# A change to a kernel

A Trainium2 kernel in raw Bass. Each change is traced through the code before it is run; then its result is given, and at the end why.

## The inputs

From the reference program:

~~~python
D_MODEL = 1024
BATCH = 1
SEQ = 128
DEPTH = 2
DEC_BATCH = 1
DEC_SEQ = 256
PAST_LEN = 128
GRID_W = 64
N_HEADS = 8
N_KV_HEADS = 4
HEAD_DIM = 64
KV_GROUP = N_HEADS // N_KV_HEADS
ROPE_THETA = 10000.0
Q_BLOCK = 128
ATTN_Q_W = N_HEADS * HEAD_DIM
ATTN_KV_W = N_KV_HEADS * HEAD_DIM
GMLP_GROUPS = 4
GMLP_CHUNK = 128
GMLP_GROUP_W = 128
GMLP_W = GMLP_GROUPS * GMLP_GROUP_W
DN_HEADS = 4
DN_DK = 128
DN_DV = 128
DN_W = DN_HEADS * DN_DV
DN_CHUNK = 64
CONV_K = 5
N_DIR = 2
N_BRANCH = 3
BRANCH_W = 512
IN_SIZES = (ATTN_Q_W, ATTN_KV_W, ATTN_KV_W, GMLP_W, GMLP_W, 3 * DN_W, N_DIR * DN_HEADS, N_DIR * DN_HEADS, DN_W, N_BRANCH * D_MODEL)
IN_W = sum(IN_SIZES)
FFN_DIM = 2816
N_EXPERTS = 8
TOP_K = 2
EXPERT_DIM = 1408
N_MOD = 6
EPS = 1e-6
kernel_name = 'hybrid_diffusion_prefix_trunk_step'
~~~

The reference program's inputs, by name, type and shape:

~~~text
x_prompt: float32 [1, 128, 1024]
x_sample: float32 [1, 256, 1024]
cache_attn_k: float32 [1, 2, 128, 4, 64]
cache_attn_v: float32 [1, 2, 128, 4, 64]
state_delta: float32 [1, 2, 2, 4, 128, 128]
c: float32 [1, 1024]
c_ctx: float32 [1024]
ada_w: float32 [2, 1024, 6144]
ada_b: float32 [2, 6144]
norms: float32 [2, 4, 1024]
w_in: float32 [2, 1024, 7184]
qk_norm: float32 [2, 2, 64]
gmlp_norm: float32 [2, 512]
gmlp_ws: float32 [2, 4, 128, 128]
gmlp_bs: float32 [2, 4, 128]
dn_conv: float32 [2, 5, 1536]
dn_a_log: float32 [2, 2, 4]
dn_dt_bias: float32 [2, 2, 4]
dn_norm: float32 [2, 128]
w_branch: float32 [2, 3, 512, 1024]
w_out: float32 [2, 1024, 1024]
ffn_w_gate: float32 [1, 1024, 2816]
ffn_w_up: float32 [1, 1024, 2816]
ffn_w_down: float32 [1, 2816, 1024]
moe_router: float32 [1, 1024, 8]
moe_w_gate: float32 [1, 8, 1024, 1408]
moe_w_up: float32 [1, 8, 1024, 1408]
moe_w_down: float32 [1, 8, 1408, 1024]
~~~

## The kernel

This version passes the check below. Parts that the changes do not touch are left out, as marked.

~~~python
import math
from contextlib import ExitStack
import numpy as np
# ... lines 4 to 9 stand in the diff
ALU = mybir.AluOpType
ACT = mybir.ActivationFunctionType
AX = mybir.AxisListType
P = 128
D = 1024
KT = D // P
DEPTH = 2
CTX, LAT = 128, 256
TOK = CTX + LAT
# ... lines 19 to 21 left out
DNH, DK = 4, 128
CHUNK = 64
CONV_K = 5
FFN = 2816
NE, ED = 8, 1408
EPS = 1e-6
TOP_K, SLOTS = 2, P
NI = 1 + (TOP_K * TOK + (NE - 1) * (SLOTS - 1)) // SLOTS + 1
MIN_ITEMS = TOP_K * TOK // SLOTS
FG, FE = FFN // P, ED // P
C_QA, C_KA, C_U, C_V, C_DN, C_BA, C_Z, C_GATE = 0, 512, 1024, 1536, 2048, 3584, 3600, 4112
NSLOT = 4
SLOT = 4096
CROW = CTX + LAT + 4 * (CONV_K // 2)
COUT = CROW - (CONV_K - 1)
LAT0 = CTX + 4
SEG = ((0, 0, CTX), (1, CTX, TOK))
T_QKV, T_BA, T_A, T_UV, T_G, T_Z = 0, 12, 15, 21, 27, 51
N_PROJ = 54
LEVELS = (1, 2, 4, 8, 16, 32)
ADA_FIRST = (0, 1, 2, 3)
# ... lines 43 to 46 left out
PER = dict(proj_mm=N_PROJ, proj_ev=N_PROJ, sq=4, stat=4, root=4, rinv=4, xn=2, h_a=8, h_v=8, x_new=2,
# ... lines 48 to 55 left out
           br_mm=8, br_ev=8, wo_mm=8, wo_ev=8)
TILE = ((0, 0), (1, 2), (2, 1))
TCOL = (0, LAT0, LAT0 + P)
def constants():
    i, j = np.arange(P)[:, None], np.arange(P)[None, :]
    same = (i // CHUNK) == (j // CHUNK)
    parts = [np.eye(P), (i >= j) & same, (i <= j) & same, same, np.ones((P, P))]
# ... lines 63 to 72 left out
    parts.append(np.tile([EPS, DK * EPS, 1.0], (P, 1)))
    parts.append(np.tile(np.arange(NE), (P, 1)))
# ... lines 75 to 78 left out
    parts += [i <= j, np.tile(np.arange(P) + 1.0, (P, 1)), np.tile((e[None] < e[:, None]).reshape(1, -1), (P, 1)),
# ... lines 80 to 85 left out
def build(nc, cst_d, x_prompt, x_sample, cache_k, cache_v, state_in, c, c_ctx, ada_w, ada_b, norms, w_in, qk_norm,
          gmlp_norm, gmlp_ws, gmlp_bs, dn_conv, dn_a_log, dn_dt_bias, dn_norm, w_branch, w_out, ffn_g, ffn_u, ffn_d,
          router, moe_g, moe_u, moe_d, xpark, y_prompt, y_sample, new_k, new_v, new_s):
    ctx = ExitStack()
    with ctx:
        def sb(name, n, dt=F32):
# ... lines 92 to 104 stand in the diff
        modv = sb("modv", DEPTH * 96)
        sm = sb("small", 768)
        def v3(ap, a):
            return ap.rearrange("p (a b) -> p a b", a=a)
        hT, xT = v3(H[:, :], KT), v3(RX[:, 0:KT * TOK], KT)
        yT = v3(RX[:, 3072:6144], KT)
        sqT, sqP = v3(GT[:, 0:3072], KT), v3(CV[:, 0:3072], KT)
        gates = v3(GT[:, :], 24)
        pre = v3(GT[:, 0:12 * CROW], 12)
        dsq = v3(GT[:, 12 * CROW:12 * CROW + 8 * COUT], 8)
        cv = v3(CV[:, :], 12)
# ... lines 116 to 142 left out
        gsc = GT[:, 7168:7680]
        rt = [GT[:, 384 * i:384 * (i + 1)].rearrange("p (h a q) -> p h a q", h=12, a=2) for i in range(4)]
        def dn(d, i):
            return v3(RX[:, (9 * d + i) * 512:(9 * d + i + 1) * 512], DNH)
        B_M, B_QK, B_QEG, B_MT, B_T, B_U, B_W, B_VU, B_KW = range(9)
        B_CT, B_KD, B_VN = B_M, B_MT, B_T
        state = RX[:, 9216:10240].rearrange("p (d h e) -> p d h e", d=2, h=DNH)
        osum = v3(OT[:, 3072:4608], NT)
        zs = v3(CV[:, 0:1536], NT)
# ... lines 152 to 158 stand in the diff
            assert m_off[0] <= 9216
            return GT[:, m_off[0] - n:m_off[0]]
        ehid, xg = v3(gt(FE * SLOTS), FE), v3(gt(KT * SLOTS), KT)
        ytok, scatT = gt(D), gt(TOK)
# ... lines 163 to 166 left out
        before, item = v3(route[:, 2 * P:2 * P + NE * NE], NE), route[:, 2 * P + NE * NE:NROUTE]
# ... lines 168 to 193 left out
        oh0, oh1, comb = (v3(small(24), NT) for _ in range(3))
        baw = OT[:, 4224:4352]
        dngain = sb("dngain", DK)
        rs = sb("rstd", TOK)
        rtw = sb("routerw", KT * NE)
        B = [ctx.enter_context(nc.psum_tensor(f"bank{i}", [P, 512], F32)) for i in range(8)]
# ... lines 200 to 210 stand in the diff
        def wait(eng, name, layer, n):
            if PER[name] * layer + n > 0:
                eng.wait_ge(S[name], PER[name] * layer + n)
        def linker(eng, step):
            n = [0]
            def link(ins):
                n[0] += 1
                ins.then_inc(step, 1)
                eng.wait_ge(step, n[0])
            return link
        WIN = [C_DN, C_DN + 512, C_DN + 1024, C_QA, C_KA, C_U, C_V] + [C_GATE + 512 * i for i in range(6)] + [C_Z]
        WIN_END = [4, 8, 12, T_A + 3, T_A + 6, T_UV + 3, T_UV + 6] + [T_G + 4 * (i + 1) for i in range(6)] + [T_Z + 3]
        FF_GU, FF_DN = 11, 8
        order = [("ada", n) for n in ADA_FIRST]
        for layer, at in enumerate(ADA_AT):
# ... lines 226 to 232 stand in the diff
        WIN = [C_DN, C_DN + 512, C_DN + 1024, C_QA, C_KA, C_U, C_V] + [C_GATE + 512 * i for i in range(6)] + [C_Z]
        WIN_END = [4, 8, 12, T_A + 3, T_A + 6, T_UV + 3, T_UV + 6] + [T_G + 4 * (i + 1) for i in range(6)] + [T_Z + 3]
        def at_ring(*key):
            return order.index(key)
        def slot(unit):
            return unit % NSLOT
        def wslot(unit, k, n):
# ... lines 240 to 248 stand in the diff
            k = slot(U_MOE + j % M_SLOT)
            return ring[:, k * SLOT:(k + 1) * SLOT]
        def m_dmas(j):
            return 2 if j < M_GU else 1
        def m_sem(j):
            return ots_full if j % M_SLOT == M_SLOT - 1 else s_slot[slot(U_MOE + j % M_SLOT)]
        def m_full(j, i):
            s = j % M_SLOT
            at_start = 0 if s == M_SLOT - 1 else full(U_MOE + s - NSLOT)
            here = m_dmas(s) + (m_dmas(s + M_SLOT) if j >= M_SLOT else 0)
            return 16 * (m_dmas(s) + m_dmas(s + M_SLOT)) * i + at_start + 16 * here
        block = ctx.enter_context(nc.Block())
        @block.sync
# ... lines 262 to 285 stand in the diff
            sp.dma_start(xtok[:, 1:3], x_sample[0].rearrange("(t p) n -> p t n", p=P)).then_inc(x_in, 16)
            for u, (kind, *at) in enumerate(order):
                if u == 1:
                    sp.wait_ge(rows_in, 96)
                if kind == "w" and at[1] == 4:
# ... lines 291 to 297 stand in the diff
                elif kind == "w":
                    layer, i = at
                    if i < 14:
                        load(u, wslot(u, KT, 512), w_in[layer, :, WIN[i]:WIN[i] + 512].rearrange("(k p) n -> p k n", p=P))
                    elif i < 18:
                        n0 = 256 * (i - 14)
                        src = w_branch[layer, :, :, n0:n0 + 256].rearrange("b (k p) n -> p (b k) n", p=P)
                        load(u, wslot(u, 12, 256), src)
# ... lines 306 to 311 stand in the diff
                    load(u, d[:, 0], ffn_g[0, :, n0:n0 + 256].rearrange("(k p) n -> p k n", p=P))
                    load(u, d[:, 1], ffn_u[0, :, n0:n0 + 256].rearrange("(k p) n -> p k n", p=P))
                else:
                    n0 = P * (at[0] - FF_GU)
                    load(u, wslot(u, FG, P), ffn_d[0, :, n0:n0 + P].rearrange("(k p) n -> p k n", p=P))
            def moe_load(e, j):
                ex = slice(0, 1) if e is None else bass.ds(e, 1)
                if j < M_GU:
                    n = 256 if j < M_GU - 1 else P
                    d = m_place(j)[:, 0:16 * n].rearrange("p (g k n) -> p g k n", g=2, k=KT)
                    for g, w in enumerate((moe_g, moe_u)):
                        src = w[0, ex, :, 256 * j:256 * j + n].rearrange("a (k p) n -> p (a k) n", p=P)
                        sp.dma_start(d[:, g], src).then_inc(m_sem(j), 16)
                else:
                    n0 = 256 * (j - M_GU)
# ... lines 327 to 333 stand in the diff
            for j in range(M_SLOT, M_GU + M_DN):
                sp.wait_ge(mg_mm, j - M_SLOT + 1)
                moe_load(None, j)
            sp.wait_ge(tbl_ok, 1)
            n_items = sp.value_load(table[0:1, NI:NI + 1], min_val=MIN_ITEMS, max_val=NI - 1)
            with sp.Fori(1, n_items) as i:
                e = sp.value_load(table[0:1, bass.ds(i, 1)], min_val=0, max_val=NE - 1)
                for j in range(M_GU + M_DN):
                    if j == 0:
                        sp.wait_ge(mg_mm, M_GU * i)
                    elif j < M_SLOT:
                        sp.wait_ge(dn_mm, M_DN * i + (j - M_DN))
                    else:
                        sp.wait_ge(mg_mm, M_GU * i + (j - M_SLOT + 1))
                    sp.sem_inc(sp_turn, 1)
                    moe_load(e, j)
            for t in range(NT):
                sp.wait_ge(xo_ev, 2 * t + 2)
                dst = y_prompt[0] if t == 0 else y_sample[0, (t - 1) * P:t * P, :]
                sp.dma_start(dst, v3(GT[:, 0:3072], NT)[:, t]).then_inc(y_out, 16)
            sp.wait_ge(y_out, 16 * NT)
        @block.gpsimd
        def _(pool):
# ... lines 357 to 367 left out
            pool.dma_start(RX[:, 6144:6144 + NMASK], cst_d[:, NRES:NRES + NMASK]).then_inc(mask_in, 16)
            for layer in range(DEPTH):
                wait(pool, "x_new", layer, 0)
                for dst, src in ((v3(baw, KT), w_in[layer, :, C_BA:C_BA + 16].rearrange("(k p) n -> p k n", p=P)),
# ... lines 372 to 376 left out
                    pool.dma_start(dst, src).then_inc(lw_in, 16)
# ... lines 378 to 383 left out
                pool.dma_start(new_k[0, layer].rearrange("t h d -> t (h d)"), qkv[:, 0, 512:768]).then_inc(kv_out, 16)
                pool.dma_start(new_v[0, layer].rearrange("t h d -> t (h d)"), qkv[:, 0, 768:1024]).then_inc(kv_out, 16)
                pool.wait_ge(kv_out, 32 * (layer + 1))
# ... lines 387 to 392 left out
                for pair in range(3):
# ... lines 394 to 423 left out
                    if pair == 0:
                        wait(pool, "s_st", layer, 4)
                        for d in range(2):
                            pool.dma_start(new_s[0, layer, d].rearrange("h k e -> k h e"), state[:, d]).then_inc(st_out, 16)
                        pool.wait_ge(st_out, 32 * (layer + 1))
                        for d in range(2):
                            pool.dma_start(state[:, d], state_in[0, layer, d].rearrange("h k e -> k h e")).then_inc(st_in, 16)
# ... lines 431 to 433 left out
                pool.dma_start(xT, xpark.rearrange("p (k n) -> p k n", k=KT)).then_inc(unparked, 16)
            wait(pool, "br_ev", 1, 8)
            pool.dma_start(route, cst_d[:, NRES + NMASK:NCST]).then_inc(route_in, 16)
            pool.wait_ge(unparked, 16 * DEPTH)
            pool.wait_ge(kv_out, 32 * DEPTH)
            pool.wait_ge(st_out, 32 * DEPTH)
        @block.tensor
        def _(pe):
            mm = nc.tensor.matmul
            def tr(out, in_):
                return nc.tensor.transpose(out, in_, ident)
            def arrived(unit):
                pe.wait_ge(s_slot[slot(unit)], full(unit))
# ... lines 447 to 458 left out
            def ada_row(n, k, b):
                u = at_ring("ada", n)
                if k == 0:
                    arrived(u)
                    if n >= 2:
                        pe.wait_ge(ada_cp, n - 1)
                last = mm(B[b + n % 2][0:2, :], scT[:, :, k], wslot(u, KT, 512)[:, k], start=k == 0, stop=k == KT - 1)
                if k == KT - 1:
                    last.then_inc(ada_mm, 1)
            def ada_turn(n, b, buf):
                pe.wait_ge(ada_ev, n + 1)
# ... lines 470 to 483 stand in the diff
                    last = mm(B[2][:, 0:TOK], ones, sq[:, k], start=k == 0, stop=k == KT - 1)
                last.then_inc(S["stat"], 1)
            def bank_free(layer, n):
                wait(pe, "proj_ev", layer, n - 1)
            def feature_tile(layer, n, unit, m):
                bank_free(layer, n)
                w = wslot(unit, KT, 512)
                for k in range(KT):
                    last = mm(B[n % 2][:, 0:TOK], w[:, k, m * P:(m + 1) * P], hT[:, k], start=k == 0, stop=k == KT - 1)
                last.then_inc(S["proj_mm"], 1)
            def token_tiles(layer, n, unit):
                arrived(unit)
                w = wslot(unit, KT, 512)
                for t in range(NT):
# ... lines 498 to 500 left out
                    last.then_inc(S["proj_mm"], 1)
            for layer in range(DEPTH):
                at = ADA_AT[layer]
                def unit(i):
                    return at_ring("w", layer, i)
# ... lines 506 to 514 left out
                wait(pe, "h_a", layer, 4)
                wait(pe, "h_v", layer, 4)
# ... lines 517 to 521 left out
                for t in range(NT):
# ... lines 523 to 526 left out
                    last.then_inc(S["proj_mm"], 1)
# ... lines 528 to 530 left out
                wait(pe, "dsq", layer, 1)
                for j in range(8):
                    if j >= 2:
                        wait(pe, "droot", layer, j - 1)
                    mm(B[2 + j % 2][:, 0:COUT], ones, dsq[:, j], start=True, stop=True).then_inc(S["dst"], 1)
# ... lines 536 to 634 left out
                for pair in range(3):
# ... lines 636 to 690 left out
                    for step in range(2):
                        for d in range(2):
# ... lines 693 to 699 left out
                            elif pair == 1:
                                pe.wait_ge(st_in, 32 * (layer + 1))
# ... lines 702 to 737 left out
                for m in range(8):
# ... lines 739 to 749 left out
                    last.then_inc(S["br_mm"], 1)
                wait(pe, "br_ev", layer, 8)
                for m in range(8):
                    if m % 4 == 0:
                        arrived(unit(18 + m // 4))
                    if m >= 2:
                        wait(pe, "wo_ev", layer, m - 1)
                    w = wslot(unit(18 + m // 4), KT, 512)
                    for k in range(KT):
# ... lines 759 to 800 stand in the diff
                        for k in range(KT):
                            last = mm(B[6][:, NE * t:NE * (t + 1)], hT[:, k, t * P:(t + 1) * P], v3(rtw[:, :], KT)[:, k],
                                      start=k == 0, stop=k == KT - 1)
                    last.then_inc(rl_mm, 1)
                    for n in range(2 * NT):
                        t, half = divmod(n, 2)
                        for k in range(4):
                            last = tr(B[H_BANK[n]][:, k * P:(k + 1) * P], hT[:, 4 * half + k, t * P:(t + 1) * P])
                        last.then_inc(ht_mm, 1)
                    pe.wait_ge(rl_ok, 1)
                    pe.wait_ge(route_in, 16)
# ... lines 812 to 816 left out
                    last.then_inc(rk_mm, 1)
# ... lines 818 to 824 left out
                    def scatter(i):
                        pe.wait_ge(yt_ok, 2 * i + 2)
                        pe.wait_ge(wt_ev, i + 1)
                        for m in range(KT):
                            pe.wait_ge(sc_ad, KT * i + (m if m else 1))
                            mm(B[6 + m % 2][:, 0:TOK], ytok[:, m * P:(m + 1) * P], scatT, start=True, stop=True).then_inc(sc_mm, 1)
                    pe.wait_ge(ht_ev, 2 * NT)
# ... lines 832 to 834 left out
                    with pe.Fori(0, n_items) as i:
# ... lines 836 to 858 left out
                        for j in range(M_DN):
                            pe.wait_ge(m_sem(M_GU + j), m_full(M_GU + j, i))
                            w = m_place(M_GU + j)[:, 0:FE * 256].rearrange("p (k n) -> p k n", k=FE)
                            for k in range(FE):
                                last = mm(B[2 + j // 2][:, 256 * (j % 2):256 * (j % 2 + 1)], ehid[:, k], w[:, k], start=k == 0,
                                          stop=k == FE - 1)
# ... lines 865 to 871 stand in the diff
                    for k in range(4):
                        last = tr(B[2 + 2 * t + half][:, k * P:(k + 1) * P], xT[:, 4 * half + k, t * P:(t + 1) * P])
                    last.then_inc(xo_mm, 1)
        @block.scalar
        def _(act):
            go = nc.scalar.activation
            link = linker(act, act_step)
            def copy(out, in_):
                return go(out, in_, ACT.Copy)
            act.wait_ge(rt_ev, 4)
            go(rows[:, 160:176], rows[:, 160:176], ACT.Silu).then_inc(sc_ok, 1)
            for t in range(NT):
                for half in range(2):
                    act.wait_ge(xt_mm, 2 * t + half + 1)
                    copy(xT[:, 4 * half:4 * half + 4, t * P:(t + 1) * P], v3(B[2 + 2 * t + half][:, :], 4)).then_inc(xt_ev, 1)
            def square(src, dst):
                go(dst, src, ACT.Square).then_inc(S["sq"], 1)
            def root(layer, q):
                wait(act, "stat", layer, q)
                go(rs[:, :], B[2][:, 0:TOK], ACT.Sqrt, bias=eps1, scale=1.0 / D).then_inc(S["root"], 1)
            def modulate(layer, q, a):
                wait(act, "xn", layer, q)
                act.wait_ge(mod_ok, 4 * layer + (1 if a == 0 else 3))
                for k in range(4):
# ... lines 896 to 898 left out
                    last.then_inc(S["h_a"], 1)
            def ada_copy(n, b, buf):
                act.wait_ge(ada_mm, n + 1)
                copy(ada_rows(n, buf), B[b + n % 2][0:2, :]).then_inc(ada_ev, 1)
            act.wait_ge(xt_ev, 2 * NT)
            for layer in range(DEPTH):
                at = ADA_AT[layer]
                def evac(n, out, func=ACT.Copy, width=512):
                    wait(act, "proj_mm", layer, n + 1)
# ... lines 908 to 921 left out
                for j in range(12):
                    wait(act, "proj_mm", layer, j + 1)
                    copy(pre[:, j, 2:2 + CTX], B[j % 2][:, 0:CTX])
                    copy(pre[:, j, CTX + 6:CTX + 6 + LAT], B[j % 2][:, CTX:TOK]).then_inc(S["proj_ev"], 1)
# ... lines 926 to 928 left out
                for t in range(NT):
                    wait(act, "proj_mm", layer, T_A + t + 1)
                    for a in range(2):
                        src = B[(T_A + t) % 2][:, 256 * a:256 * a + 256].rearrange("p (b c d) -> p b c d", b=2, c=2)
                        dst = qkv[:, t, 256 * a:256 * a + 256].rearrange("p (c b d) -> p b c d", b=2, c=2)
# ... lines 934 to 972 left out
                for i in range(6):
                    wait(act, "kvt_mm", layer, i + 1)
                    dst = vtok[:, i] if i < 3 else ktok[:, i - 3]
# ... lines 976 to 988 left out
                for i in range(n_at + 3):
# ... lines 990 to 998 left out
                    if 1 <= i <= n_at:
# ... lines 1000 to 1004 left out
                        copy(PTb[:, j % 2, 0:w], B[4 + j % 2][:, 0:w]).then_inc(S["at_pt"], 1)
                    if i >= 10 and i % 8 == 2:
                        t = i // 8 - 1
                        wait(act, "at_pv", layer, 8 * (t + 1))
                        copy(oT[:, 0, :, t * P:(t + 1) * P], v3(B[6 + t % 2][:, :], 4)).then_inc(S["at_o"], 1)
# ... lines 1010 to 1015 left out
                for pair in range(3):
# ... lines 1017 to 1023 left out
                    for s in range(1, len(LEVELS)):
                        gate()
                        for d in range(2):
                            wait(act, "d_w", layer, 10 * pair + 2 * (s - 1) + d + 1)
                            copy(dn(d, B_W), v3(B[2 + 3 * d][:, :], 4)).then_inc(S["d_we"], 1)
                    for d in range(2):
                        wait(act, "d_uw", layer, 2 * pair + d + 1)
                        copy(dn(d, B_VU), v3(B[2 + 3 * d][:, :], 4))
                        copy(dn(d, B_KW), v3(B[3 + 3 * d][:, :], 4)).then_inc(S["d_uwe"], 1)
# ... lines 1033 to 1037 left out
                go(RX[:, 6144:7680], OT[:, 3072:4608], ACT.Square).then_inc(S["oc_sq"], 1)
# ... lines 1039 to 1041 left out
                go(GT[:, :], GT[:, :], ACT.Sigmoid).then_inc(S["gsig"], 1)
                wait(act, "oc_mm", layer, 3)
                for t in range(NT):
                    copy(oT[:, 2, :, t * P:(t + 1) * P], v3(B[2 + t][:, :], 4)).then_inc(S["oc_ev"], 1)
                ada_copy(at["oc"][0], 6, KK_)
                for m in range(8):
                    wait(act, "wo_mm", layer, m + 1)
                    copy(yT[:, m], B[m % 2][:, 0:TOK]).then_inc(S["wo_ev"], 1)
                wait(act, "wo_ev", layer, 8)
# ... lines 1051 to 1074 stand in the diff
                        act.wait_ge(ht_mm, n + 1)
                        copy(h2tok[:, n // 2, 512 * (n % 2):512 * (n % 2 + 1)], B[H_BANK[n]][:, :]).then_inc(ht_ev, 1)
                    act.wait_ge(rl_c, 1)
                    go(m8[:, 1::8], m8[:, 1::8], ACT.Exp).then_inc(rl_e, 1)
                    def gathered(i):
                        for half in range(2):
                            act.wait_ge(ga_mm, 2 * i + half + 1)
                            copy(xg[:, 4 * half:4 * half + 4], v3(B[4 + half][:, :], 4)).then_inc(ga_ev, 1)
                    gathered(0)
                    n_items = act.value_load(table[0:1, NI:NI + 1], min_val=MIN_ITEMS, max_val=NI - 1)
                    with act.Fori(0, n_items) as i:
# ... lines 1086 to 1092 left out
                        copy(scatT, B[6][:, 0:TOK]).then_inc(wt_ev, 1)
                        gathered(i + 1)
                        for half in range(2):
                            act.wait_ge(dn_mm, M_DN * i + 2 * half + 2)
                            copy(ytok[:, 512 * half:512 * (half + 1)], B[2 + half][:, :]).then_inc(yt_ok, 1)
                    act.wait_ge(sc_ad, KT * n_items + KT + 1)
# ... lines 1099 to 1105 stand in the diff
                    copy(v3(GT[:, 0:3072], NT)[:, t, 512 * half:512 * (half + 1)], B[2 + 2 * t + half][:, :]).then_inc(xo_ev, 1)
        @block.vector
        def _(dve):
# ... lines 1109 to 1118 left out
            for i, (lo, n) in enumerate(((0, 64), (64, 96), (160, 24), (184, 120))):
                dve.wait_ge(rt_mm, 4)
                v.tensor_copy(rows[:, lo:lo + n], B[0][:, i * P:i * P + n]).then_inc(rt_ev, 1)
            dve.wait_ge(rt_ev, 4)
            dve.wait_ge(mask_in, 16)
            v.tensor_copy(lmask[:, :], RX[:, 6144:6144 + NMASK]).then_inc(bf_ok, 1)
            dve.wait_ge(xt_ev, 2 * NT)
            def ada_take(n, b):
                layer, i = divmod(n, ADA_U)
                dve.wait_ge(ada_t, n + 1)
                dst = mod[:, layer].rearrange("p a k s -> p (a k) s")[:, 4 * i:4 * i + 4]
                v.tensor_tensor(dst, v3(B[b + n % 2][:, 0:8], 4), bc(adab[:, layer, 4 * i:4 * i + 4], 2), ALU.add).then_inc(ada_cp, 1)
# ... lines 1131 to 1140 left out
            def normed(layer, n, a, units=()):
# ... lines 1142 to 1145 left out
                for k in range(4, 8):
# ... lines 1147 to 1149 left out
                    last.then_inc(S["h_v"], 1)
# ... lines 1151 to 1159 left out
            for layer in range(DEPTH):
# ... lines 1161 to 1168 left out
                for j in range(12):
# ... lines 1170 to 1176 left out
                    ins.then_inc(S["conv"], 1)
# ... lines 1178 to 1181 left out
                v.tensor_reduce(ass, asq.rearrange("p t (h d) -> p (t h) d", d=HD), AX.X, ALU.add).then_inc(S["a_ss"], 1)
                wait(dve, "ba_l", layer, 1)
                link(v.scalar_tensor_tensor(gg, t1, 0.0, t2, ALU.max, ALU.add))
# ... lines 1185 to 1193 stand in the diff
                link(v.tensor_tensor(qk, qk, v3(ass, NT).unsqueeze(3).to_broadcast([P, NT, 12, HD]), ALU.mult))
                for t in range(NT):
                    q2 = qkv[:, t, 0:768].rearrange("p (h d) -> p h d", d=HD)
# ... lines 1197 to 1246 left out
                dve.wait_ge(kv_out, 32 * (layer + 1))
                wait(dve, "at_o", layer, 3)
                dve.wait_ge(bf_ok, 1)
                for pair in range(3):
# ... lines 1251 to 1278 left out
                    for step in range(2):
                        for d in range(2):
# ... lines 1281 to 1284 left out
                            v.tensor_tensor(dn(d, B_VN)[r], dn(d, B_VU)[r], v3(B[2 + 3 * d][r, :], 4), ALU.subtract).then_inc(S["s_vn"], 1)
# ... lines 1286 to 1304 left out
                v.tensor_reduce(oss, RX[:, 6144:7680].rearrange("p (n e) -> p n e", e=DK), AX.X, ALU.add).then_inc(S["oc_ss"], 1)
# ... lines 1306 to 1314 left out
                for m in range(8):
                    wait(dve, "br_mm", layer, m + 1)
# ... lines 1317 to 1321 left out
                dve.wait_ge(unparked, 16 * (layer + 1))
                add_branch(layer, 2, 2, 1)
                for n in at["n3"]:
# ... lines 1325 to 1327 left out
                for n in at["h3"]:
                    ada_take(n, 6)
# ... lines 1330 to 1344 stand in the diff
                else:
                    note1(v.memset(RX[:, 3072:6144], 0.0), sc_ad)
                    dve.wait_ge(rl_mm, 1)
                    lg = v3(t1.rearrange("p t n -> p (t n)"), NT)
                    link(v.tensor_copy(lg, v3(B[6][:, 0:24], NT)))
                    idx = i8.bitcast(U32)
# ... lines 1351 to 1354 left out
                    v.tensor_tensor(m8[:, 1::8], m8[:, 1::8], m8[:, 0::8], ALU.subtract).then_inc(rl_c, 1)
                    dve.wait_ge(rl_e, 1)
# ... lines 1357 to 1371 left out
                    dve.wait_ge(rk_mm, 1)
# ... lines 1373 to 1381 left out
                    lo, hi = (x.unsqueeze(1).to_broadcast([P, NI, NE]) for x in (e_lo, e_hi))
# ... lines 1383 to 1388 left out
                    v.tensor_copy(table[:, NI:NI + 1], e_hi[:, NE - 1:NE]).then_inc(tbl_ok, 1)
# ... lines 1390 to 1412 left out
                    with dve.Fori(0, n_items) as i:
# ... lines 1414 to 1418 left out
                        for j in range(M_GU):
                            n = 256 if j < M_GU - 1 else P
                            dve.wait_ge(msg_ok, M_GU * i + j + 1)
                            dst = GT[:, 2 * j * SLOTS:2 * j * SLOTS + n]
# ... lines 1423 to 1434 left out
def kernel(**inputs):
# ... lines 1436 to 1440 left out
    for name in _INS:
        a = np.ascontiguousarray(inputs[name])
        arrays[f"in_{name}"] = a
        args.append(nc.dram_tensor(f"in_{name}", a.shape, mybir.dt.from_np(a.dtype), kind="ExternalInput").ap())
    args.append(nc.dram_tensor("xpark", (P, KT * TOK), F32, kind="Internal").ap())
    for i, shape in enumerate(_OUTS):
        args.append(nc.dram_tensor(f"out_{i}", shape, F32, kind="ExternalOutput").ap())
# ... lines 1448 to 1450 left out
~~~

## The check

Each version is built for the chip and then run in the instruction-level simulator with its race detector on. The run must end, and the outputs must be finite and agree with the reference within bounds. A version can fail by a data race, a semaphore race, a deadlock, NaN or inf, wrong values, a read of memory that it has not written, or a refusal by the build. The simulator fills memory that was never written with NaN and refuses most reads of bytes that still belong to an earlier tile.

## Change 1, to the kernel above

~~~diff
--- before.py
+++ after.py
@@ -4,6 +4,7 @@
 import concourse.bass as bass
 from concourse import mybir
 F32 = mybir.dt.float32
+F32R = mybir.dt.float32r
 BF16 = mybir.dt.bfloat16
 U32 = mybir.dt.uint32
 I32 = mybir.dt.int32
@@ -92,13 +93,20 @@
             return ctx.enter_context(nc.sbuf_tensor(name, [P, n], dt))
         def sem(name):
             return ctx.enter_context(nc.semaphore(name))
-        ring = sb("ring", NSLOT * SLOT)
-        H = sb("hT", KT * TOK)
-        GT = sb("gates", 24 * TOK)
-        CV = sb("conv", 12 * COUT)
+        place = {}
+        def sb_at(name, n):
+            t = sb(name, n)
+            place[name] = nc.sbuf_base - 4 * n
+            return t
+        def upper(name, where, first, n):
+            return nc.alloc_sbuf_tensor_at(name, [P, n], F32R, offset=place[where] + 4 * first)
+        ring = sb_at("ring", NSLOT * SLOT)
+        H = sb_at("hT", KT * TOK)
+        GT = sb_at("gates", 24 * TOK)
+        CV = sb_at("conv", 12 * COUT)
         KK_ = sb("ktok", NT * 512)
         OT = sb("oT", 12 * TOK)
-        RX = sb("work", 10240)
+        RX = sb_at("work", 10240)
         cst = sb("cst", NRES)
         lmask = sb("lmask", 2 * len(LEVELS) * P, BF16)
         rows = sb("rowsT", 64 + 96 + 24 + 120)
@@ -152,7 +160,13 @@
         merged = v3(CV[:, 1536:4608], KT)
         btmp = [RX[:, 6144 + 384 * i:6528 + 384 * i] for i in range(3)]
         sgb = v3(RX[:, 6144:6912], 2)
-        hid = v3(GT[:, 0:FG * TOK], FG)
+        ringS = upper("ring_split", "ring", 0, NSLOT * SLOT)
+        hT_hi = v3(upper("hT_hi", "work", 7168, KT * TOK)[:, :], KT)
+        hT_lo = v3(upper("hT_lo", "hT", 0, KT * TOK)[:, :], KT)
+        hid_hi = v3(upper("hid_hi", "gates", 0, FG * TOK)[:, :], FG)
+        hid_lo = v3(upper("hid_lo", "conv", 0, FG * TOK)[:, :], FG)
+        hidf = v3(GT[:, FG * TOK:FG * TOK + 2 * TOK], 2)
+        ada_buf = RX[:, 6144:7168]
         m_off = [0]
         def gt(n):
             m_off[0] += n
@@ -200,11 +214,11 @@
         s_slot = [sem(f"slot{i}_full") for i in range(NSLOT)]
         S = {n: sem(n) for n in PER}
         (cst_in, mask_in, rows_in, x_in, bf_ok, rt_mm, rt_ev, sc_ok, xt_mm, xt_ev, ada_mm, ada_ev, ada_t, ada_cp, mod_ok, lw_in, cache_in, dn_in, parked,
-         unparked, kv_out, st_out, st_in, y_out, gu_g, gu_u, gu_s, gu_h, down_mm, down_ev, rl_mm, rl_c, rl_e, rl_ok, rk_mm, tbl_ok, ht_mm, ht_ev, route_in,
+         unparked, kv_out, st_out, st_in, y_out, gu_g, gu_u, gu_s, gu_f, gu_hi, gu_h, hs_a, hs_ok, w_hi, w_lo, down_mm, down_ev, rl_mm, rl_c, rl_e, rl_ok, rk_mm, tbl_ok, ht_mm, ht_ev, route_in,
          ots_full, mg_mm, msg_ok, mh_ok, wsel_ok, sel_ok, ga_mm, ga_ev, wt_mm, wt_ev, dn_mm, yt_ok, sc_mm, sc_ad,
          xo_mm, xo_ev, sp_turn, act_step, dve_step, pool_step) = (sem(n) for n in (
             "cst_in mask_in rows_in x_in bf_ok rt_mm rt_ev sc_ok xt_mm xt_ev ada_mm ada_ev ada_t ada_cp mod_ok lw_in cache_in dn_in parked "
-            "unparked kv_out st_out st_in y_out gu_g gu_u gu_s gu_h down_mm down_ev rl_mm rl_c rl_e rl_ok rk_mm tbl_ok ht_mm ht_ev route_in "
+            "unparked kv_out st_out st_in y_out gu_g gu_u gu_s gu_f gu_hi gu_h hs_a hs_ok w_hi w_lo down_mm down_ev rl_mm rl_c rl_e rl_ok rk_mm tbl_ok ht_mm ht_ev route_in "
             "ots_full mg_mm msg_ok mh_ok wsel_ok sel_ok ga_mm ga_ev wt_mm wt_ev dn_mm yt_ok sc_mm sc_ad "
             "xo_mm xo_ev sp_turn act_step dve_step pool_step").split())
         H_BANK = (0, 1, 3, 4, 5, 7)
@@ -226,7 +240,7 @@
             for ada, first, last in (("n1", 0, 7), ("at", 7, 13), ("z", 13, 14), ("oc", 14, 20), ("n3", 0, 0), ("h3", 0, 0)):
                 order += [("ada", n) for n in at[ada]] + [("w", layer, i) for i in range(first, last)]
             if layer == 0:
-                order += [("ff", i) for i in range(FF_GU + FF_DN)]
+                order += [(kind, i) for i in range(FF_GU + FF_DN) for kind in ("ff", "ff_hi")]
             order += [("ada", n) for n in at["n4"]]
         U_MOE = len(order)
         M_GU, M_DN, M_SLOT = 6, 4, 5
@@ -240,9 +254,41 @@
             s = slot(unit)
             return ring[:, s * SLOT:s * SLOT + k * n].rearrange("p (k n) -> p k n", k=k)
         def dmas(unit):
+            if unit < U_MOE and order[unit][0] == "ff_hi":
+                return 0
             return 2 if unit < U_MOE and order[unit][0] == "ff" and order[unit][1] < FF_GU else 1
         def full(unit):
             return 16 * sum(dmas(u) for u in range(unit % NSLOT, unit + 1, NSLOT))
+        def freed(eng, unit):
+            if unit < NSLOT:
+                return
+            kind, *at = order[unit - NSLOT]
+            if kind == "ada":
+                eng.wait_ge(ada_mm, at[0] + 1)
+            elif kind == "w":
+                layer, i = at
+                if i < 14:
+                    wait(eng, "proj_mm", layer, WIN_END[i])
+                elif i < 18:
+                    wait(eng, "br_mm", layer, 2 * (i - 13))
+                else:
+                    wait(eng, "wo_mm", layer, 4 * (i - 17))
+            elif at[0] < FF_GU:
+                eng.wait_ge(gu_u, 2 * (at[0] + 1))
+            else:
+                eng.wait_ge(down_mm, at[0] - FF_GU + 1)
+        FF_LOOP = 4
+        def ff_arrived(eng, j, it):
+            u = at_ring("ff", j)
+            eng.wait_ge(s_slot[slot(u)], full(u) + ((full(u + 2 * FF_LOOP) - full(u)) * it if it is not None else 0))
+        def ff_parts(j):
+            u = at_ring("ff", j)
+            r0, h0 = slot(u) * SLOT, slot(u + 1) * SLOT
+            n, parts = (KT * 256, 2) if j < FF_GU else (FG * P, 1)
+            return [(ring[:, r0 + g * n:r0 + (g + 1) * n], ringS[:, h0 + g * n:h0 + (g + 1) * n],
+                     ringS[:, r0 + g * n:r0 + (g + 1) * n]) for g in range(parts)]
+        def ff_part(j, it, g):
+            return 2 * FF_LOOP * it + 2 * j + g + 1 if it is not None else 2 * min(j, FF_GU) + max(j - FF_GU, 0) + g + 1
         def m_place(j):
             if j % M_SLOT == M_SLOT - 1:
                 return OT[:, 0:SLOT]
@@ -262,24 +308,6 @@
         def _(sp):
             def load(unit, dst, src):
                 sp.dma_start(dst, src).then_inc(s_slot[slot(unit)], 16)
-            def freed(unit):
-                if unit < NSLOT:
-                    return
-                kind, *at = order[unit - NSLOT]
-                if kind == "ada":
-                    sp.wait_ge(ada_mm, at[0] + 1)
-                elif kind == "w":
-                    layer, i = at
-                    if i < 14:
-                        wait(sp, "proj_mm", layer, WIN_END[i])
-                    elif i < 18:
-                        wait(sp, "br_mm", layer, 2 * (i - 13))
-                    else:
-                        wait(sp, "wo_mm", layer, 4 * (i - 17))
-                elif at[0] < FF_GU:
-                    sp.wait_ge(gu_u, 2 * (at[0] + 1))
-                else:
-                    sp.wait_ge(down_mm, at[0] - FF_GU + 1)
             sp.dma_start(cst[:, :], cst_d[:, 0:NRES]).then_inc(cst_in, 16)
             xtok = v3(RX[:, 3072:6144], NT)
             sp.dma_start(xtok[:, 0], x_prompt[0]).then_inc(x_in, 16)
@@ -291,7 +319,8 @@
                     wait(sp, "xn", at[0], 1)
                     wait(sp, "sq", at[0], 1)
                     sp.dma_start(xpark.rearrange("p (k n) -> p k n", k=KT), xT).then_inc(parked, 16)
-                freed(u)
+                if kind != "ff_hi":
+                    freed(sp, u)
                 if kind == "ada":
                     layer, i = divmod(at[0], ADA_U)
                     load(u, wslot(u, KT, 512), ada_w[layer, :, 512 * i:512 * (i + 1)].rearrange("(k p) n -> p k n", p=P))
@@ -306,6 +335,8 @@
                     else:
                         n0 = 512 * (i - 18)
                         load(u, wslot(u, KT, 512), w_out[layer, :, n0:n0 + 512].rearrange("(k p) n -> p k n", p=P))
+                elif kind == "ff_hi":
+                    continue
                 elif at[0] < FF_GU:
                     d = ring[:, slot(u) * SLOT:(slot(u) + 1) * SLOT].rearrange("p (g k n) -> p g k n", g=2, k=KT)
                     n0 = 256 * at[0]
@@ -327,7 +358,7 @@
                     src = moe_d[0, ex, :, n0:n0 + 256].rearrange("a (k p) n -> p (a k) n", p=P)
                     sp.dma_start(m_place(j)[:, 0:FE * 256].rearrange("p (k n) -> p k n", k=FE), src).then_inc(m_sem(j), 16)
             for j in range(4):
-                freed(U_MOE + j)
+                freed(sp, U_MOE + j)
                 moe_load(None, j)
             wait(sp, "br_mm", 1, 8)
             moe_load(None, 4)
@@ -470,14 +501,14 @@
                 for m in range(4):
                     last = nc.tensor.transpose(B[b + n % 2][:, 2 * m:2 * m + 2], ada_rows(n, buf)[:, m * P:(m + 1) * P], ident[0:2, 0:2])
                 last.then_inc(ada_t, 1)
-            def ada_units(units, b):
+            def ada_units(units, b, buf=KK_):
                 for j, n in enumerate(units):
                     for k in range(KT):
                         ada_row(n, k, b)
                     if j:
-                        ada_turn(n - 1, b, KK_)
+                        ada_turn(n - 1, b, buf)
                 if units:
-                    ada_turn(units[-1], b, KK_)
+                    ada_turn(units[-1], b, buf)
             def sum_squares(layer, q, sq):
                 wait(pe, "sq", layer, q)
                 for k in range(KT):
@@ -759,42 +790,46 @@
                         last = mm(B[m % 2][:, 0:TOK], w[:, k, (m % 4) * P:(m % 4 + 1) * P], merged[:, k], start=k == 0, stop=k == KT - 1)
                     last.then_inc(S["wo_mm"], 1)
                 sum_squares(layer, 2, sqP)
-                ada_units(at["n3"], 6)
+                ada_units(at["n3"], 6, ada_buf)
                 sum_squares(layer, 3, sqT)
-                ada_units(at["h3"], 6)
+                ada_units(at["h3"], 6, ada_buf)
                 wait(pe, "h_a", layer, 8)
                 wait(pe, "h_v", layer, 8)
-                def gate_up(i, r, n, slot_unit, w0):
-                    k0 = slot(slot_unit) * SLOT
-                    w = ring[:, k0:k0 + 16 * n].rearrange("p (g k n) -> p g k n", g=2, k=KT)
-                    for g, (done, used) in enumerate(((gu_g, gu_s), (gu_u, gu_h))):
-                        if w0 is not None:
-                            pe.wait_ge(used, w0)
-                        for k in range(KT):
-                            last = mm(B[2 * g + r][:, 0:TOK], w[:, g, k, (r % (n // P)) * P:(r % (n // P) + 1) * P], hT[:, k],
-                                      start=k == 0, stop=k == KT - 1)
-                        last.then_inc(done, 1)
+                def split_product(out, w_hi, w_lo, x_hi, x_lo, n):
+                    for k in range(n):
+                        mm(out, w_hi(k), x_hi[:, k], start=k == 0, stop=False)
+                        mm(out, w_hi(k), x_lo[:, k], start=False, stop=False)
+                        last = mm(out, w_lo(k), x_hi[:, k], start=False, stop=k == n - 1)
+                    return last
+                def gate_up(j, it=None):
+                    first = 2 * j + (2 * FF_LOOP * it if it is not None else 0)
+                    parts = [(v3(hi, KT), v3(lo, KT)) for _, hi, lo in ff_parts(j)]
+                    for r in range(2):
+                        for g, (done, used) in enumerate(((gu_g, gu_s), (gu_u, gu_h))):
+                            if r == 0:
+                                pe.wait_ge(w_lo, ff_part(j, it, g))
+                            if j:
+                                pe.wait_ge(used, first + r - 1)
+                            hi, lo = parts[g]
+                            split_product(B[2 * g + r][:, 0:TOK], lambda k: hi[:, k, r * P:(r + 1) * P],
+                                          lambda k: lo[:, k, r * P:(r + 1) * P], hT_hi, hT_lo, KT).then_inc(done, 1)
                 if layer == 0:
-                    for i in range(3):
-                        arrived(at_ring("ff", i))
-                        for r in range(2):
-                            gate_up(2 * i + r, r, 256, at_ring("ff", i), 2 * i + r - 1 if i else None)
+                    pe.wait_ge(hs_ok, 2)
+                    gate_up(0)
                     with pe.Fori(0, 2) as it:
-                        for j in range(4):
-                            u = at_ring("ff", 3 + j)
-                            pe.wait_ge(s_slot[slot(u)], full(u) + (full(u + 4) - full(u)) * it)
-                            for r in range(2):
-                                gate_up(0, r, 256, u, 8 * it + 6 + 2 * j + r - 1)
+                        for j in range(1, 1 + FF_LOOP):
+                            gate_up(j, it)
+                    for j in range(1 + 2 * FF_LOOP, FF_GU):
+                        gate_up(j)
                     pe.wait_ge(gu_h, FG)
                     for m in range(8):
-                        u = at_ring("ff", FF_GU + m)
-                        arrived(u)
+                        j = FF_GU + m
+                        pe.wait_ge(w_lo, ff_part(j, None, 0))
                         if m >= 2:
                             pe.wait_ge(down_ev, m - 1)
-                        w = wslot(u, FG, P)
-                        for k in range(FG):
-                            last = mm(B[4 + m % 2][:, 0:TOK], w[:, k], hid[:, k], start=k == 0, stop=k == FG - 1)
-                        last.then_inc(down_mm, 1)
+                        (_, hi, lo), = ff_parts(j)
+                        split_product(B[4 + m % 2][:, 0:TOK], lambda k: v3(hi, FG)[:, k], lambda k: v3(lo, FG)[:, k],
+                                      hid_hi, hid_lo, FG).then_inc(down_mm, 1)
                 else:
                     pe.wait_ge(ada_cp, 2 * ADA_U)
                     for t in range(NT):
@@ -865,7 +900,7 @@
                             last.then_inc(dn_mm, 1)
                     scatter(n_items)
                 sum_squares(layer, 4, sqP)
-                ada_units(at["n4"], 6)
+                ada_units(at["n4"], 6, ada_buf)
             wait(pe, "x_new", DEPTH, 0)
             for t in range(NT):
                 for half in range(2):
@@ -1051,24 +1086,39 @@
                 square(yT, sqP)
                 root(layer, 2)
                 for n in at["n3"]:
-                    ada_copy(n, 6, KK_)
+                    ada_copy(n, 6, ada_buf)
                 wait(act, "x_new", layer, 1)
                 square(xT, sqT)
                 root(layer, 3)
                 modulate(layer, 2, 3)
                 for n in at["h3"]:
-                    ada_copy(n, 6, KK_)
-                def silu(idx, r, prev):
+                    ada_copy(n, 6, ada_buf)
+                def silu(idx, r, later):
                     act.wait_ge(gu_g, idx + 1)
-                    if prev is not None:
-                        act.wait_ge(gu_h, prev)
+                    if later:
+                        act.wait_ge(gu_h, idx - 1)
                     go(sgb[:, r], B[r][:, 0:TOK], ACT.Silu).then_inc(gu_s, 1)
                 if layer == 0:
-                    for i in range(6):
-                        silu(i, i % 2, i - 1 if i >= 2 else None)
+                    def upper_parts(j, it=None):
+                        ff_arrived(act, j, it)
+                        if j < 2:
+                            freed(act, at_ring("ff_hi", j))
+                        for raw, hi, _ in ff_parts(j):
+                            copy(hi, raw).then_inc(w_hi, 1)
+                    def unit(j, it=None):
+                        upper_parts(j + 1, it)
+                        for r in range(2):
+                            silu(2 * j + r + (2 * FF_LOOP * it if it is not None else 0), r, j > 0)
+                    copy(hT_hi[:, 0:4], hT[:, 0:4]).then_inc(hs_a, 1)
+                    upper_parts(0)
+                    unit(0)
                     with act.Fori(0, 2) as it:
-                        for i in range(8):
-                            silu(8 * it + 6 + i, i % 2, 8 * it + 5 + i)
+                        for j in range(1, 1 + FF_LOOP):
+                            unit(j, it)
+                    for j in range(1 + 2 * FF_LOOP, FF_GU):
+                        unit(j)
+                    for m in range(1, 8):
+                        upper_parts(FF_GU + m)
                     act.wait_ge(down_ev, 8)
                 else:
                     for n in range(2 * NT):
@@ -1099,7 +1149,7 @@
                 square(yT, sqP)
                 root(layer, 4)
                 for n in at["n4"]:
-                    ada_copy(n, 6, KK_)
+                    ada_copy(n, 6, ada_buf)
             for t in range(NT):
                 for half in range(2):
                     act.wait_ge(xo_mm, 2 * t + half + 1)
@@ -1185,9 +1235,11 @@
                 link(v.scalar_tensor_tensor(gg, gg, -1.0, expa.unsqueeze(1).to_broadcast([P, NT, 8]), ALU.mult, ALU.mult))
                 v.tensor_scalar(gm[:, :, 0], gg, chsel[:, 0:1], None, ALU.mult)
                 v.tensor_scalar(gm[:, :, 1], gg, chsel[:, 1:2], None, ALU.mult).then_inc(S["g_ok"], 1)
-                wait(dve, "droot", layer, 8)
-                link(v.reciprocal(dsq, dsq))
-                v.tensor_tensor(cv[:, 0:8], cv[:, 0:8], dsq, ALU.mult).then_inc(S["qkn"], 1)
+                for j in range(8):
+                    wait(dve, "droot", layer, j + 1)
+                    link(v.reciprocal(dsq[:, j], dsq[:, j]))
+                    last = v.tensor_tensor(cv[:, j], cv[:, j], dsq[:, j], ALU.mult)
+                last.then_inc(S["qkn"], 1)
                 wait(dve, "a_rt", layer, 1)
                 link(v.reciprocal(ass, ass))
                 qk = qkv[:, :, 0:768].rearrange("p t (h d) -> p t h d", d=HD)
@@ -1330,15 +1382,36 @@
                 def hidden(idx, r):
                     dve.wait_ge(gu_s, idx + 1)
                     dve.wait_ge(gu_u, idx + 1)
-                    dst = hid[:, bass.ds(idx, 1)].rearrange("p a n -> p (a n)")
-                    v.tensor_tensor(dst, B[2 + r][:, 0:TOK], sgb[:, r], ALU.mult).then_inc(gu_h, 1)
+                    hi, lo = (x[:, bass.ds(idx, 1)].rearrange("p a n -> p (a n)") for x in (hid_hi, hid_lo))
+                    v.tensor_tensor(hidf[:, r], B[2 + r][:, 0:TOK], sgb[:, r], ALU.mult).then_inc(gu_f, 1)
+                    dve.wait_ge(gu_f, idx + 1)
+                    v.tensor_copy(hi, hidf[:, r]).then_inc(gu_hi, 1)
+                    dve.wait_ge(gu_hi, idx + 1)
+                    v.tensor_tensor(lo, hidf[:, r], hi.bitcast(F32), ALU.subtract).then_inc(gu_h, 1)
+                def lower_parts(j, it=None):
+                    for g, (raw, hi, lo) in enumerate(ff_parts(j)):
+                        dve.wait_ge(w_hi, ff_part(j, it, g))
+                        v.tensor_tensor(lo, raw, hi.bitcast(F32), ALU.subtract).then_inc(w_lo, 1)
+                def unit(j, it=None):
+                    lower_parts(j + 1, it)
+                    for r in range(2):
+                        hidden(2 * j + r + (2 * FF_LOOP * it if it is not None else 0), r)
                 if layer == 0:
-                    for i in range(6):
-                        hidden(i, i % 2)
+                    wait(dve, "h_v", layer, 8)
+                    link(v.tensor_copy(hT_hi[:, 4:8], hT[:, 4:8]))
+                    v.tensor_tensor(hT_lo[:, 4:8], hT[:, 4:8], hT_hi[:, 4:8].bitcast(F32), ALU.subtract).then_inc(hs_ok, 1)
+                    dve.wait_ge(hs_a, 1)
+                    v.tensor_tensor(hT_lo[:, 0:4], hT[:, 0:4], hT_hi[:, 0:4].bitcast(F32), ALU.subtract).then_inc(hs_ok, 1)
+                    lower_parts(0)
+                    unit(0)
                     with dve.Fori(0, 2) as it:
-                        for i in range(8):
-                            hidden(8 * it + 6 + i, i % 2)
+                        for j in range(1, 1 + FF_LOOP):
+                            unit(j, it)
+                    for j in range(1 + 2 * FF_LOOP, FF_GU):
+                        unit(j)
                     for m in range(8):
+                        if m < 7:
+                            lower_parts(FF_GU + m + 1)
                         dve.wait_ge(down_mm, m + 1)
                         v.tensor_copy(yT[:, m], B[4 + m % 2][:, 0:TOK]).then_inc(down_ev, 1)
                     dve.wait_ge(down_ev, 8)
~~~

### Trace

1. Hunks in order.
- `F32R` is added. `sb_at` records offsets, and `upper` places F32R tensors over `ring`, `work`, `hT`, `gates` and `conv`.
- `hid` becomes `hid_hi`, `hid_lo` and `hidf`. `ada_buf` is RX 6144:7168.
- New semaphores: gu_f, gu_hi, hs_a, hs_ok, w_hi, w_lo.
- `order` gets an `ff_hi` entry after each `ff`. `dmas` gives it 0, and `freed` moves out and takes an engine.
- `ff_arrived`, `ff_parts` and `ff_part` are new. SP skips `ff_hi`.
- PE: `ada_units` takes a buffer; `split_product` does three matmuls per k; `gate_up` goes by unit, with a loop over units 1..8.
- ACT: `upper_parts`, a copy of hT 0:4 into `hT_hi`, and a new silu order.
- DVE: the dsq normalisation goes per j; `hidden` becomes three instructions; `lower_parts` and the hT split are new.

2. Do the aliases fit? `hT_hi` takes RX 7168..10240, which is exactly RX's end. `hid_hi` takes 22*384 = 8448 words of 9216 in GT, and `hidf` takes 8448..9216. `hid_lo` starts at CV, which holds 12*388 = 4656 words, so it runs on through KK_ (1536) to 6192 and into OT words 0..2256. These three are allocated consecutively and each is a multiple of 32 bytes, so no gap arises. `baw` at OT 4224 is clear of it. KK_ is now covered, which explains `ada_buf` for n3, h3 and n4.

3. Are the old contents of those bytes dead? `merged` and `sqP` in CV are read by PE before gate_up(0). DVE writes `hid_lo` only after `dve.wait_ge(gu_u, idx + 1)`, a later PE completion. The same holds for the KK_ transposes and for `sqT` in GT. `sgb` overlaps `ada_buf`, and silu waits gu_g, which follows the h3 transposes. After the FFN, `square(yT, sqP)` comes behind `act.wait_ge(down_ev, 8)`, hence after PE's last read of `hid_lo`. The body of `ada_rows`, and where `route` lies, are left out.

4. Ring slots. Let ff 0 be unit u0. ff j is u0+2j with its hi half in the next slot, so two units fill four slots. SP for ff j looks at order[u-4] = ff j-2 and waits gu_u >= 2(j-1). gu_u rises last at r=1, g=1, so both slots of unit j-2 have been read. For j = 11 the value is 20, for 12 it is 22, and for 13 it is down_mm >= 1. ACT writes hi(j) only after `ff_arrived`, whose DMA came after that wait. For j < 2, `freed(act, at_ring("ff_hi", j))` supplies the wait itself. The slots close.

5. Counts in the loop. `full(u+8) - full(u)` is two units of 2 DMAs, so 64. Trip 0 prefetches units 2..5, trip 1 prefetches 6..9, and the tail units 9 and 10 prefetch 10 and 11. `ff_part(2,0,0)` = 5. With it=1 and j=5, it is 8+10+1 = 19, unit 9's first part. For j=11 it is 23, and for j=18 it is 22+7+1 = 30 = 22+8. All match one increment per part.

6. Can it deadlock? ACT in unit(j) wants ff j+1, which needs gate_up(j-1) finished. That needs gu_s >= 2(j-1) and gu_h >= 2(j-1), both from units up to j-2, plus w_lo of unit j-1, which was made in unit(j-2). In the down phase, DVE at m=1 runs lower_parts(13), needing down_mm >= 1, already met at m=0. No cycle appears.

7. PSUM. At r, `used` must reach first+r-1, so index first+r-2 on the same bank has been consumed: j=1, r=0 gives 1 and j=1, r=1 gives 2. Each group has start only at k=0's first product and stop at the last. One group fills a bank's 384 columns, so no `first_mm` damages another. gate_up(0) follows `wait(pe, "h_a", layer, 8)`, which follows the earlier readers of bank 2.

8. `hidden`. `hidf` write, gu_f wait, hi, gu_hi wait, lo: each read of DVE's own write has a wait. Overwriting `hidf[:, r]` two indices later is covered, because gu_s idx+1 came after ACT's gu_h >= idx-1. `lower_parts` reads raw and writes lo over it elementwise, after w_hi. Matmul operands are F32R on both sides, and each is written through an F32R output. The dsq rewrite waits droot j+1 and links before the multiply.

9. The hT split, DVE side: `wait(dve, "h_v", layer, 8)` precedes reading hT 4:8, and `link` precedes reading hT_hi. The in-place lo for 0:4 waits hs_a. PE waits `hs_ok` 2. These are ordered.

10. The hT split, ACT side: `copy(hT_hi[:, 0:4], hT[:, 0:4]).then_inc(hs_a, 1)`. Who writes hT 0:4? ACT itself, in `modulate(layer, 2, 3)`, each k ending with `last.then_inc(S["h_a"], 1)`. Which wait on h_a stands between on ACT? After modulate come `ada_copy(n, 6, ada_buf)` for h3, waiting on ada_mm, then the definitions, then the copy. PE's h3 rows precede PE's own wait on h_a, so ada_mm carries nothing about h_a. The left-out lines of modulate sit inside its k loop before the increment, so they cannot wait for the last k's write. k=3 at least is therefore unordered with the copy's read.

11. Is same-engine order enough there? ACT's queue is strict FIFO, but the Trainium skill's VectorE page says that in-order issue does not make a same-engine read-after-write safe. It reports a stale read for a ScalarE accumulator output used by the next op too, removed by a semaphore or by one intervening op. An h3 ada_copy may intervene, yet that is no ordering by semaphore. The kernel treats the case alike elsewhere: `act.wait_ge(xt_ev, 2 * NT)` before squaring xT, and `wait(act, "wo_ev", layer, 8)` before `square(yT, sqP)`. Before this change ACT never read hT in the printed lines, so no h_a wait was needed. This suspicion stays open as a fault.

12. Remaining place: the other ACT reads (`raw`) come from DMA with `ff_arrived`, so they are ordered. The n4 `ada_copy` over `sgb` follows down_ev, after DVE's reads.

13. Weighing. Slots, counts, banks and aliasing close. One access does not: ACT's read of hT 0:4 behind its own modulate writes with no wait on h_a, where the matching DVE read has one. It is met in layer 0, before the first gate product, on every schedule. The forecast is a data race report on hT. The residual doubt is whether the detector counts same-engine order on ScalarE as sufficient.

Verdict before the run: it fails with a data race (chance of passing: 22 in 100).

### Result

The version failed with a data race.

~~~text
RaceCondition: Single-core race (core 0)
READ(hT) without proper synchronization with prior op WRITE(hT) which is Activation instruction #269, but this READ is only synchronized with Activation instructions through #268.
Prior Instruction I-7248 : ACT Activation wait:S[mod_ok]>=3 out=[dt.float32@hT_set:[[3072, 128], [1, 128]]] in=[dt.float32@hT_set:[[3072, 128], [1, 128]], dt.float32@modv_set+48:[[192, 128], [1, 1]], dt.float32@modv_set+64:[[192, 128], [1, 1]], 0] func=ActivationFunctionType.Identity 
Current Instruction I-7260 : ACT Activation out=[dt.float32r@hT_hi_50_set:[[3072, 128], [1, 1536]]] in=[dt.float32@hT_set:[[3072, 128], [1, 1536]], 0, 1, 0] func=ActivationFunctionType.Copy  update:S[hs_a]++1
~~~

## Trying a fix

Step 10 found this fault: the READ(hT) is I-7260, the copy into `hT_hi` that raises `hs_a`; the WRITE(hT) is I-7248, instruction #269 of `modulate`, while the read is synchronized only through #268. ACT lacks a wait for `h_a` of 8.

~~~diff
--- before.py
+++ after.py
@@ -1110,4 +1110,5 @@
                         for r in range(2):
                             silu(2 * j + r + (2 * FF_LOOP * it if it is not None else 0), r, j > 0)
+                    wait(act, "h_a", layer, 8)
                     copy(hT_hi[:, 0:4], hT[:, 0:4]).then_inc(hs_a, 1)
                     upper_parts(0)
~~~

`PER` gives `h_a` 8 per layer, four from each `modulate`, so the count of 8 is reached only when ACT's last write of hT 0:4 has completed. PE already waits for the same value. Every increment precedes the wait in ACT's own stream and needs nothing that comes later, so no deadlock arises. The race stopped the run before the FFN, so a second fault in slots, counts or aliases may still show; the trace's steps 3 to 8 found none. Chance of passing: 80 in 100.

The patched version passed the check.

The run confirms the repair in the simulator; the patched version was not run on a chip. The patch cures the fault: all eight `h_a` increments must arrive before ACT reads `hT` 0:4. It gives up only the start of that copy beside the last `modulate` writes. "instruction #269 of `modulate`" misreads the message: #269 counts Activation instructions, and that I-7248 stands in `modulate` is likely, since its body is left out.

## Why change 1 failed

The rule is that issue order on ACT does not order its own read after its write; it comes from the message. Before the change the FFN's printed reader of `hT` was PE, behind its own `h_a` wait. The Trainium skill's VectorE page measures a stale ScalarE accumulator output used as the next op's `scale`, and none with one op between. Here other instructions stand between I-7248 and I-7260, so whether this copy would read stale data on a chip is unclear.

The trace in hindsight. The forecast was right. Step 10 decided it, and its "k=3 at least" is a true lower bound; the pair reported starts at column 0. The counts hold on recount: 4656, 6192 and 2256 words, the 64 per trip, parts 5, 19, 23 and 30. Step 10 reasoned about the left-out body of `modulate`, and step 11's remark that ACT did not read `hT` "in the printed lines" rests on the same gap: I-7248 both reads and writes `hT`. The message settles the doubt of step 13: same-engine order on ScalarE does not satisfy the detector. The pass of the patched version agrees with the closures of steps 3 to 9 in the simulator.

To carry over. When a change makes an engine read a buffer that the same engine wrote earlier, look before the read for an explicit drain of that engine, or for a wait on that write's own completion semaphore, or on one that is raised only after that write has completed; a wait that only the other consumers make does not cover it.
